# A change to a kernel

A Trainium2 kernel in Tile for eight cores. Each change is traced through the code before it is run; then its result is given, and at the end why.

## The inputs

From the reference program:

~~~python
D_MODEL = 1024
BATCH = 1
SEQ = 256
DEPTH = 2
DEC_BATCH = 1
DEC_SEQ = 1024
PAST_LEN = 512
GRID_W = 64
MLA_HEADS = 4
QK_NOPE = 128
QK_ROPE = 64
V_HEAD = 128
Q_RANK = 256
KV_RANK = 128
MLA_WIDTH = MLA_HEADS * V_HEAD
CONV_GROUPS = 4
CONV_WIDTH = 256
CONV_K = 3
CMLP_GROUPS = 4
CMLP_WIDTH = 256
CHUNK = 128
MIX_WIDTH = MLA_WIDTH + CONV_WIDTH + CMLP_WIDTH
IN_WIDTH = Q_RANK + KV_RANK + QK_ROPE + 3 * CONV_WIDTH + 2 * CMLP_WIDTH
N_EXPERTS = 16
EC_FACTOR = 2
EXPERT_FF = D_MODEL // 2
ROPE_BASE = 10000.0
EPS = 1e-6
Q_BLOCK = 128
kernel_name = "hybrid_mla_conv_gmlp_ec_diffusion_step"
_drawn_inputs = setup_float32
def setup_float32(seed: int = 0) -> dict:
    key = jax.random.key(0)
    ks = jax.random.split(key, 26)
    f32 = jnp.float32
    def nrm(k, shape, scale):
        return jax.random.normal(k, shape, f32) * scale
    return {
        "x_prompt": nrm(ks[0], (BATCH, SEQ, D_MODEL), 1.0),
        "x_sample": nrm(ks[1], (DEC_BATCH, DEC_SEQ, D_MODEL), 1.0),
        "cache_ckv": nrm(ks[2], (DEC_BATCH, DEPTH, PAST_LEN, KV_RANK), 1.0),
        "cache_krope": nrm(ks[3], (DEC_BATCH, DEPTH, PAST_LEN, QK_ROPE), 1.0),
        "c": nrm(ks[4], (DEC_BATCH, D_MODEL), 1.0),
        "c_ctx": nrm(ks[5], (D_MODEL,), 1.0),
        "w_ada": nrm(ks[6], (DEPTH, D_MODEL, 6 * D_MODEL), 0.5 * D_MODEL ** -0.5),
        "b_ada": nrm(ks[7], (DEPTH, 6 * D_MODEL), 0.02),
        "norm1_g": 1.0 + nrm(ks[8], (DEPTH, D_MODEL), 0.05),
        "norm2_g": 1.0 + nrm(ks[9], (DEPTH, D_MODEL), 0.05),
        "w_in": nrm(ks[10], (DEPTH, D_MODEL, IN_WIDTH), D_MODEL ** -0.5),
        "q_norm_g": 1.0 + nrm(ks[11], (DEPTH, Q_RANK), 0.05),
        "kv_norm_g": 1.0 + nrm(ks[12], (DEPTH, KV_RANK), 0.05),
        "w_uq": nrm(ks[13], (DEPTH, Q_RANK, MLA_HEADS * (QK_NOPE + QK_ROPE)), Q_RANK ** -0.5),
        "w_ukv": nrm(ks[14], (DEPTH, KV_RANK, MLA_HEADS * (QK_NOPE + V_HEAD)), KV_RANK ** -0.5),
        "conv_w": nrm(ks[15], (DEPTH, CONV_K, CONV_WIDTH), CONV_K ** -0.5),
        "spatial_w": nrm(ks[16], (DEPTH, CMLP_GROUPS, CHUNK, CHUNK), CHUNK ** -0.5),
        "spatial_b": 1.0 + nrm(ks[17], (DEPTH, CMLP_GROUPS, CHUNK), 0.1),
        "w_out": nrm(ks[18], (DEPTH, MIX_WIDTH, D_MODEL), MIX_WIDTH ** -0.5),
        "w_router": nrm(ks[19], (DEPTH, D_MODEL, N_EXPERTS), D_MODEL ** -0.5),
        "w_gate": nrm(ks[20], (DEPTH, N_EXPERTS, D_MODEL, EXPERT_FF), D_MODEL ** -0.5),
        "w_up": nrm(ks[21], (DEPTH, N_EXPERTS, D_MODEL, EXPERT_FF), D_MODEL ** -0.5),
        "w_down": nrm(ks[22], (DEPTH, N_EXPERTS, EXPERT_FF, D_MODEL), EXPERT_FF ** -0.5),
        "final_norm_g": 1.0 + nrm(ks[23], (D_MODEL,), 0.05),
    }
def setup_float32(seed=0):
    import zlib
    import numpy as np
    out = dict(_drawn_inputs(seed))
    spreads = {}
    factors = {'cache_ckv': 7.129, 'cache_krope': 8.0, 'norm2_g': 3.54, 'q_norm_g': 8.0}
    for name, (base, spread) in spreads.items():
        noise = np.random.default_rng([zlib.crc32(name.encode()), seed]).standard_normal(out[name].shape)
        drawn = base * np.exp(spread * noise) if base else spread * noise
        out[name] = __import__('jax').numpy.asarray(drawn.astype(out[name].dtype))
    for name, factor in factors.items():
        out[name] = (out[name] * factor).astype(out[name].dtype)
    return out
def setup_inputs():
    return {k: jnp.asarray(v).astype(jnp.bfloat16) for k, v in setup_float32(0).items()}
~~~

## The kernel

This version passes the check below. Parts that the changes do not touch are left out, as marked.

~~~python
import math
import numpy as np
from concourse import bass, mybir
F32 = mybir.dt.float32
BF = mybir.dt.bfloat16
FH = mybir.dt.float16
FR = mybir.dt.float32r
AF = mybir.ActivationFunctionType
OP = mybir.AluOpType
AX = mybir.AxisListType
RG = [list(range(8))]
SHARD = ("core_a", "core_b", "hbm")
EPS = 1e-6
SCALE = 192 ** -0.5
NT = 160
# ... lines 16 to 53 left out
def kernel(tc, ins, outs):
# ... lines 55 to 59 left out
    with ExitStack() as st:
        cst = st.enter_context(tc.tile_pool(name="cst", bufs=1))
        wp = st.enter_context(tc.tile_pool(name="wp", bufs=1))
        ap_ = st.enter_context(tc.tile_pool(name="act", bufs=1))
        sm = st.enter_context(tc.tile_pool(name="small", bufs=2))
# ... lines 65 to 72 left out
        def A(ph, shape, dt, name, bufs=1, at=None, grp=None):
            key = (ph, name)
            if key not in offs:
                n = int(np.prod(shape[1:])) * (4 if dt == F32 else 2)
                n = (n + 127) // 128 * 128
                if at is not None:
                    offs[key] = offs[(ph, at)] if isinstance(at, str) else at
                else:
                    offs[key] = cur[grp or ph]
                    cur[grp or ph] += n * bufs
            return ar.tile(shape, dt, tag=f"{ph}_{name}", name=f"{ph}_{name}", bufs=bufs, offset=offs[key])
        V, S, G, T, SY = nc.vector, nc.scalar, nc.gpsimd, nc.tensor, nc.sync
        def P1(shape, name, dt=F32):
            return ps.tile(shape, dt, tag="p1", name=name)
        def P2(shape, name, dt=F32):
            return ps2.tile(shape, dt, tag="p2", name=name)
        def mm(out, pairs):
            n = len(pairs)
            for i, (l, r) in enumerate(pairs):
                T.matmul(out, lhsT=l, rhs=r, start=(i == 0), stop=(i == n - 1))
        def split(hi, lo, src):
            S.copy(hi, src)
            V.tensor_tensor(lo, src, hi, op=OP.subtract)
# ... lines 96 to 111 left out
        xT = cst.tile([128, 8, NT], F32, name="xT")
# ... lines 113 to 124 left out
        ctab = cst.tile([128, 162], F32, name="ctab")
        ident = com[:, 0:128]
# ... lines 127 to 140 left out
        identh = cst.tile([128, 128], FH, name="identh")
# ... lines 142 to 144 left out
        goneb = cst.tile([4, 256], BF, name="goneb")
# ... lines 146 to 160 left out
        vT = cst.tile([128, 128], F32, name="vT")
# ... lines 162 to 168 left out
        cview = ce[:].rearrange("p (s k) -> p k s", s=2)
        V.tensor_copy(cr[:, :, 0:2], cview)
        V.tensor_tensor(cr[:, :, 2:4], cview, cr[:, :, 0:2], op=OP.subtract)
# ... lines 172 to 178 stand in the diff
        V.tensor_copy(vT[:, 16:32], aps[:, 12:28])
        xpp = P1([128, 8, 32], "xpp", BF)
        for k in range(8):
            T.transpose(xpp[:, k, :], xp_in[:, k * 128:(k + 1) * 128], identb[0:32, 0:32])
# ... lines 183 to 189 left out
        mods = []
        def modulation(l, wa):
            mp = P1([128, 6, 4], "mp")
            for c in range(6):
                mm(mp[:, c, :], [(wa[:, k, c * 128:(c + 1) * 128], cr[:, k, :]) for k in range(8)])
            mh = sm.tile([128, 6, 2], F32, tag="mh", name="mh")
# ... lines 196 to 213 left out
        def gather(dst, src, pat):
            with tc.collective(replica_groups=RG, shared_outs=[dst[:]], sems=1) as cc:
                (recv,) = cc.sems
                inc = cc.remote_dma_broadcast_einops(dst[:], src[:], remote_sem=recv, repeat=pat)
                cc.wait_inc(recv, inc, acquire=[dst[:]])
        def a2a(dst, src, pat):
            with tc.collective(replica_groups=RG, shared_outs=[dst[:]], sems=1) as cc:
                (recv,) = cc.sems
                inc = cc.remote_dma_broadcast_einops(dst[:], src[:], remote_sem=recv, rearrange=pat)
# ... lines 223 to 226 left out
            r = sm.tile([128, width], F32, tag="rstd", name="rstd")
# ... lines 228 to 230 left out
        def rstd_rows(srcs, n, width):
            sq = ap_.tile([128, len(srcs), width], FR, tag=f"sq{len(srcs)}", name="sq")
            for i, s_ in enumerate(srcs):
                S.activation(sq[:, i, :], s_, AF.Square)
            return rstd_of([(onesf[:], sq[:, i, :]) for i in range(len(srcs))], n, width)
# ... lines 236 to 278 stand in the diff
                return hf, hh, hl, h16
        def rotcols(dst, src):
            d = dst.rearrange("p k (b a c) -> p k b a c", b=2, a=2)
            s = src.rearrange("p k (b a c) -> p k b a c", b=2, a=2)
# ... lines 283 to 285 left out
        def load_mixer(l, gate=None):
            w = {}
            w["uq"] = wp.tile([128, 2, 768], BF, tag="w_uq", name=f"w_uq{l}")
            w["ukv"] = wp.tile([128, 1024], BF, tag="w_ukv", name=f"w_ukv{l}")
            w["ck"] = wp.tile([128, 4, 128], BF, tag="ck", name=f"ck{l}")
# ... lines 291 to 293 left out
            def load(t, src, g=None):
                if g is not None:
                    first = t
                    while len(first.shape) > 2:
                        first = first[:, 0]
                    G.tensor_copy(first[0:1, 0:1], g)
                SY.dma_start(t, src)
            def small(g):
                load(w["uq"][:], ins["w_uq"][l].rearrange("(k p) c -> p k c", p=128), g)
                load(w["ukv"][:], ins["w_ukv"][l], g)
                load(w["ck"][:], ins["cache_ckv"][0, l].rearrange("(j p) c -> p j c", p=128), g)
                load(w["ckr"][:], ins["cache_krope"][0, l].rearrange("(j p) c -> p j c", p=128), g)
# ... lines 306 to 318 stand in the diff
            G.tensor_copy(w["kr"][:, :, 0:64], w["in"][:, :, 384:448])
            rotcols(w["kr"][:, :, 64:128], w["in"][:, :, 384:448])
        def prep_mixer(l, w):
            ckr, spw = w["ckr"], w["spw"]
            w["qr"] = wp.tile([128, 4, 2, 128], BF, tag="w_qr", name=f"w_qr{l}")
            for h in range(4):
                cols = w["uq"][:, :, h * 192 + 128:h * 192 + 192]
                G.tensor_copy(w["qr"][:, h, :, 0:64], cols)
                rotcols(w["qr"][:, h, :, 64:128], cols)
            tp = P1([128, 4, 128], "tpk", BF)
# ... lines 329 to 332 left out
            tp = P1([128, 4, 128], "tpc", BF)
# ... lines 334 to 343 left out
            w["spT"] = wp.tile([128, 4, 160], BF, tag="spT", name=f"spT{l}")
# ... lines 345 to 351 left out
            w["sb"] = wp.tile([4, 160], BF, tag="sb", name=f"sb{l}")
# ... lines 353 to 364 left out
        vpid = nc.vector.partition_id()
        def mixer(l, w, md, nm, after_send):
            hf, hh, hl, h16 = nm.finish(md["sh1"])
            allt = slice(0, NT)
            def proj(out, wcols, cols=allt):
                mm(out, [p for k in range(8) for p in
                         ((wcols(k), hh[:, k, cols]), (wcols(k), hl[:, k, cols]))])
            def proj1(out, wcols, cols=allt):
                mm(out, [(wcols(k), h16[:, k, cols]) for k in range(8)])
            def wi(c0, n=128):
                return lambda k: w["in"][:, k, c0:c0 + n]
            E = A("m", [128, 528], FH, "E")
            kk = P1([128, 2, 256], "kk")
# ... lines 378 to 383 stand in the diff
            rt = A("m", [128, 128], F32, "rt")
            V.tensor_tensor(rt[:], kk[:, 1, 0:128], csT, op=OP.mult)
            rt2 = A("m", [64, 128], F32, "rt2")
# ... lines 387 to 390 left out
            tp = P1([128, 128], "tpn", FH)
# ... lines 392 to 398 left out
            px = P1([128, 2, 256], "pxc")
            for j in range(2):
                proj1(px[:, j, 0:NT], wi(960 + 128 * j))
# ... lines 402 to 412 stand in the diff
            S.copy(E[:, 448:512].rearrange("p (j c) -> p j c", j=2), pv[:])
# ... lines 414 to 428 stand in the diff
            for h in range(4):
                mm(qn[:, h, 0:NT], [(w["uq"][:, j, h * 192:h * 192 + 128], c_[:, j, :])
                                    for j in range(2) for c_ in (cqh, cql)])
# ... lines 432 to 444 left out
            q1 = A("m", [128, 4, NT], BF, "q1")
# ... lines 446 to 452 left out
            qlh = A("m", [128, 4, NT], BF, "qlh")
            qll = A("m", [128, 4, NT], BF, "qll")
# ... lines 455 to 457 left out
            vsh = A("m", [128, 256], FH, "vsh")
# ... lines 459 to 462 left out
            uT = A("m", [128, 2, NT], F32, "uT")
            S.copy(uT[:], pu[:, :, 0:NT])
            pb = P1([128, 2, 256], "pb")
            for j in range(2):
                proj1(pb[:, j, 0:NT], wi(448 + 128 * j))
            gb = A("m", [128, 2, NT], F32, "gb")
            S.copy(gb[:], pb[:, :, 0:NT])
# ... lines 470 to 477 stand in the diff
                for c in range(2):
# ... lines 479 to 592 stand in the diff
                for i in range(2):
                    d0 = (2 * dd + i) * 128
                    mm(po[:, i, 0:NT], [(w["out"][:, k, d0:d0 + 128], m_[:, k, :]) for k in (4, 5, 6, 7, 0, 1, 2, 3)
                                        for m_ in (mixh, mixl)])
                for i in range(2):
                    k = 2 * dd + i
                    for s, (a, b) in enumerate(((0, 128), (128, 160))):
                        V.scalar_tensor_tensor(xT[:, k, a:b], po[:, i, a:b], md["g1"][:, k, s:s + 1], xT[:, k, a:b],
# ... lines 601 to 607 stand in the diff
            mm(lg[0:32, 1, :], [(h_[:, k, 128:160], w["rt"][:, k, :]) for k in range(8) for h_ in (hh, hl)])
            L = A("e", [128, 2, 16], F32, "L")
            Lk = A("e", [128, 2, 16], F32, "Lk", grp="z")
# ... lines 611 to 622 left out
            for i in range(3):
                dst = Lb[:].rearrange("p t (S i e) -> p t S i e", S=8, i=3)[:, :, :, i, :]
                src = L[:].rearrange("p t (S e) -> p t S e", S=8)
# ... lines 626 to 645 left out
            HP = wp.tile([32, 8, 1024], FH, tag="w_out", name="HP")
# ... lines 647 to 669 left out
            def before(dst, row, col, j, n):
                a, b = j * 128, (j + 1) * 128
                if j:
                    V.tensor_scalar(dst[:, 0:a], row[:, 0:a], col, None, op0=OP.is_lt)
                V.scalar_tensor_tensor(dst[:, a:b], row[:, a:b], col, tie, op0=OP.subtract, op1=OP.is_le)
                if b < n:
# ... lines 676 to 682 stand in the diff
            def rank(e):
                pk = P1([128, 8], "pk")
                T.matmul(pk[:], lhsT=onesb[:], rhs=zerob[:, 0:8], start=True, stop=False)
# ... lines 686 to 696 left out
            def dispatch(e):
                px = P2([128, 8, 128], "px")
                for d in range(8):
# ... lines 700 to 706 stand in the diff
                    S.copy(Ap[:, e, :], pp[:])
                prk = P1([32, 2, 8], "prk")
# ... lines 709 to 715 stand in the diff
                                     start=False, stop=(e == 1 and j == 1 and r_ == 7))
                rcp = A("e", [32, 2, 8], F32, "rcp")
                V.tensor_copy(rcp[:], prk[:])
                OHp = A("e", [32, 8, 2, 32], FH, "OHp")
# ... lines 720 to 733 stand in the diff
                    pg = P1([128, 2, 256], "pg")
                    pu = P1([128, 2, 256], "puu")
                    for p_, w_ in ((pg, wg), (pu, wu)):
                        for i in range(2):
                            m0 = (2 * mh + i) * 128
                            mm(p_[:, i, 0:NT], [(w_[:, k, m0:m0 + 128], xg[:, e, k, :]) for k in range(8)])
                    t = A("e", [128, 2, NT], F32, "sig", bufs=2, grp="y")
                    V.tensor_scalar(t[:], pg[:, :, 0:NT], -40.0, None, op0=OP.max)
                    S.activation(t[:], t[:], AF.Exp, scale=-1.0)
                    S.activation(t[:], t[:], AF.Ln, bias=1.0)
# ... lines 744 to 772 stand in the diff
                CW = A("e", [128, 16, 128], FH, "CW", at="Gt")
                CWp = A("e", [32, 16, 32], FH, "CWp", grp="z")
                for e in range(16):
                    V.tensor_scalar(CW[:, e, :], iotah[:], rg[:, e // 2, e % 2:e % 2 + 1], Lk[:, 0, e:e + 1],
                                    op0=OP.is_equal, op1=OP.mult)
                CWv = CWp[:].rearrange("p (r e) c -> p r e c", e=2)
                for e in range(2):
# ... lines 780 to 810 stand in the diff
            for dd in range(4):
                pq = P1([128, 2, NT], "pq")
                T.matmul(pq[:].rearrange("p d t -> p (d t)"), lhsT=onesb[:], rhs=zerob[:], start=True, stop=False)
# ... lines 814 to 830 stand in the diff
                gather_expert(1, dd, True)
                pq = acc[dd]
                for i in range(2):
                    k = 2 * dd + i
                    for s, (a, b) in enumerate(((0, 128), (128, 160))):
# ... lines 836 to 851 stand in the diff
            g = EG[0:1, 0, 0:1]
            wa = wp.tile([128, 8, 768], BF, tag="wada", name="wada1")
            W[0]["load_out"](g)
            W[0]["load"](wa[:], ins["w_ada"][1].rearrange("(k p) c -> p k c", p=128), g)
            WE[0] = load_experts(0, W[0]["load"], g)
            W.append(wa)
# ... lines 858 to 874 stand in the diff
        YP = wp.tile([32, 8, 1024], BF, tag="w_out", name="YP")
        yn = [ap_.tile([128, 512], BF, tag=t, name=f"yn{i}") for i, t in enumerate(("hh", "sq8"))]
        ynp = ap_.tile([32, 1024], BF, tag="h16", name="ynp")
        for i in range(2):
            for q in (2 * i, 2 * i + 1):
                ks = slice(2 * q, 2 * q + 2)
# ... lines 881 to 889 left out
        with tc.collective(replica_groups=RG, shared_outs=[YG[0][:], YG[1][:], YP[:]], sems=3) as cc:
            prs = [(YG[0], yn[0]), (YG[1], yn[1]), (YP, ynp)]
# ... lines 892 to 899 left out
~~~

## The check

Each version is built for the chip and then run in the instruction-level simulator with its race detector on. The run must end, and the outputs must be finite and agree with the reference within bounds. A version can fail by a data race, a semaphore race, a deadlock, NaN or inf, wrong values, a read of memory that it has not written, or a refusal by the build. The simulator fills memory that was never written with NaN and refuses most reads of bytes that still belong to an earlier tile. Tile gives a tile its slot at its first write; tiles of one tag take their slots in the order in which the code first writes them, while other ready work may be reordered; a deadlock over slots is found when the kernel is built. The race detector takes semaphore waits and drains, with what follows from them, as order. Queue order serves between TensorE's matmuls and transposes, except in the row-tile case below; on another engine it does not order a compute instruction's write after an earlier compute instruction's read, whatever the distance. It also counts as data races, when nothing orders them, two engines on one PSUM bank and 32-partition quadrant, reads included; two matmuls from different row tiles of one tiling mode into one bank and quadrant; and two Pool instructions in which different Q7 cores both read or both write the same 16 partitions, the cores being counted from each operand's start partition. A wait on an engine's compute instruction covers its earlier compute instructions. Most reads of SBUF or PSUM bytes last written under another tensor's name are refused, padding included.

## Change 1, to the kernel above

~~~diff
--- before.py
+++ after.py
@@ -172,7 +172,8 @@
         xps = P1([128, 8, 128], "xps", BF)
         for k in range(8):
             T.transpose(xps[:, k, :], xs_in[:, k * 128:(k + 1) * 128], identb[:])
-        V.tensor_copy(xT[:, :, 0:128], xps[:])
+        for i in range(2):
+            (S.copy if i else V.tensor_copy)(xT[:, 4 * i:4 * i + 4, 0:128], xps[:, 4 * i:4 * i + 4, :])
         aps = P1([128, 28], "aps", BF)
         T.transpose(aps[:], arows[:], identb[0:28, 0:28])
         V.tensor_copy(vT[:, 56:68], aps[:, 0:12])
@@ -236,43 +237,26 @@
         class Norm:
             def __init__(self, Gm):
                 self.Gm = Gm
-                self.r = None
                 self.sq = ap_.tile([128, 8, NT], FR, tag="sq8", name="sq8")
                 self.hf = ap_.tile([128, 8, NT], F32, tag="hf", name="hf")
             def feed(self, k):
                 S.activation(self.sq[:, k, :], xT[:, k, :], AF.Square)
                 for s, (a, b) in enumerate(((0, 128), (128, 160))):
-                    G.tensor_scalar(self.hf[:, k, a:b], xT[:, k, a:b], self.Gm[:, k, s:s + 1], None, op0=OP.mult)
-            def feed_all(self):
-                for i in range(2):
-                    S.activation(self.sq[:, 4 * i:4 * i + 4, :], xT[:, 4 * i:4 * i + 4, :], AF.Square)
-                r = self.rstd()
-                for i in range(2):
-                    V.tensor_tensor(self.hf[:, 4 * i:4 * i + 4, :], xT[:, 4 * i:4 * i + 4, :],
-                                    r[:].unsqueeze(1).broadcast_to([128, 4, NT]), op=OP.mult)
-                self.r = r
+                    V.tensor_scalar(self.hf[:, k, a:b], xT[:, k, a:b], self.Gm[:, k, s:s + 1], None, op0=OP.mult)
             def rstd(self):
                 return rstd_of([(onesf[:], self.sq[:, k, :]) for k in range(8)], 1024, NT)
             def finish(self, sh):
-                pre = self.r is not None
-                r = None if pre else self.rstd()
+                r = self.rstd()
                 hf = self.hf
                 hh = ap_.tile([128, 8, NT], BF, tag="hh", name="hh")
                 hl = ap_.tile([128, 8, NT], BF, tag="hl", name="hl")
                 h16 = ap_.tile([128, 8, NT], FH, tag="h16", name="h16")
                 for q in range(4):
                     ks = slice(2 * q, 2 * q + 2)
-                    if not pre:
-                        V.tensor_tensor(hf[:, ks, :], hf[:, ks, :], r[:].unsqueeze(1).broadcast_to([128, 2, NT]),
-                                        op=OP.mult)
+                    V.tensor_tensor(hf[:, ks, :], hf[:, ks, :], r[:].unsqueeze(1).broadcast_to([128, 2, NT]), op=OP.mult)
                     for s, (a, b) in enumerate(((0, 128), (128, 160))):
-                        if pre:
-                            for k in (2 * q, 2 * q + 1):
-                                V.tensor_scalar(hf[:, k, a:b], hf[:, k, a:b], self.Gm[:, k, s:s + 1], sh[:, k, s:s + 1],
-                                                op0=OP.mult, op1=OP.add)
-                        else:
-                            V.tensor_tensor(hf[:, ks, a:b], hf[:, ks, a:b],
-                                            sh[:, ks, s:s + 1].broadcast_to([128, 2, b - a]), op=OP.add)
+                        V.tensor_tensor(hf[:, ks, a:b], hf[:, ks, a:b], sh[:, ks, s:s + 1].broadcast_to([128, 2, b - a]),
+                                        op=OP.add)
                     S.copy(hh[:, ks, :], hf[:, ks, :])
                     (V if q % 2 else G).tensor_tensor(hl[:, ks, :], hf[:, ks, :], hh[:, ks, :], op=OP.subtract)
                     (G if q % 2 else S).tensor_copy(h16[:, ks, :], hf[:, ks, :]) if q % 2 else S.copy(h16[:, ks, :], hf[:, ks, :])
@@ -306,13 +290,17 @@
                 load(w["spw"][:], ins["spatial_w"][l].rearrange("g p q -> p g q"), g)
                 load(w["rt"][:], ins["w_router"][l].rearrange("(k p) c -> p k c", p=128), g)
             def out(g):
+                w["out"] = wp.tile([128, 8, 1024], BF, tag="w_out", name=f"w_out{l}")
                 load(w["out"][:], ins["w_out"][l].rearrange("(k p) c -> p k c", p=128), g)
             w["in"] = wp.tile([128, 8, 1728], BF, tag="w_in", name=f"w_in{l}")
             src = ins["w_in"][l].rearrange("(k p) c -> p k c", p=128)
-            for i, (a, b) in enumerate(((256, 448), (704, 1216), (0, 256), (1216, 1728), (448, 704))):
-                load(w["in"][:, :, a:b], src[:, :, a:b], gate if i > 1 else None)
-            w["out"] = wp.tile([128, 8, 1024], BF, tag="w_out", name=f"w_out{l}")
-            w["load_small"], w["load_out"], w["load"] = small, out, load
+            def cols(parts, g):
+                for a, b in parts:
+                    load(w["in"][:, :, a:b], src[:, :, a:b], g)
+            def rest(g):
+                cols(((1216, 1728), (448, 704)), g)
+            cols(((0, 448), (704, 1216)), gate)
+            w["load_small"], w["load_out"], w["load"], w["load_rest"] = small, out, load, rest
             return w
         def prep_kr(l, w):
             w["kr"] = wp.tile([128, 8, 128], BF, tag="w_kr", name=f"w_kr{l}")
@@ -378,6 +366,10 @@
             proj(kk[:, 0, 0:NT], wi(256))
             proj(kk[:, 1, 0:NT], lambda k: w["kr"][:, k, :])
             r = rstd_rows([kk[:, 0, 0:NT]], 128, NT)
+            cq = P1([128, 2, 256], "cq")
+            for j in range(2):
+                proj(cq[:, j, 0:NT], wi(128 * j))
+            rq = rstd_rows([cq[:, 0, 0:NT], cq[:, 1, 0:NT]], 256, NT)
             ckf = A("m", [128, NT], F32, "ckf")
             V.scalar_tensor_tensor(ckf[:], kk[:, 0, 0:NT], vT[:, 72 + l:73 + l], r[:], op0=OP.mult, op1=OP.mult)
             S.copy(E[:, 0:160], ckf[:])
@@ -402,11 +394,9 @@
             z = A("m", [128, 2, 164], F32, "z")
             V.tensor_tensor(z[:, :, 1:129], px[:, :, 0:128], gc[:, :, 0:128], op=OP.mult)
             V.tensor_tensor(z[:, :, 131:163], px[:, :, 128:160], gc[:, :, 128:160], op=OP.mult)
-            zh = E[:, 512:520].rearrange("p (j c) -> p j c", j=2)
-            zl = E[:, 520:528].rearrange("p (j c) -> p j c", j=2)
-            for i, c in enumerate((1, 128, 131, 162)):
-                V.tensor_copy(zh[:, :, i:i + 1], z[:, :, c:c + 1])
-                V.tensor_tensor(zl[:, :, i:i + 1], z[:, :, c:c + 1], zh[:, :, i:i + 1], op=OP.subtract)
+            ze = E[:, 512:528].bitcast(F32).rearrange("p (j c) -> p j c", j=2)
+            V.tensor_copy(ze[:, :, 0:2], z[:, :, 1:129:127])
+            V.tensor_copy(ze[:, :, 2:4], z[:, :, 131:163:31])
             pv = P1([128, 2, 32], "pvp")
             for j in range(2):
                 proj1(pv[:, j, :], wi(1472 + 128 * j), slice(128, 160))
@@ -414,15 +404,11 @@
             EG = A("m", [128, 8, 528], FH, "EG")
             gather(EG, E, "R p c -> S p R c")
             after_send(EG)
-            cq = P1([128, 2, 256], "cq")
-            for j in range(2):
-                proj(cq[:, j, 0:NT], wi(128 * j))
-            r = rstd_rows([cq[:, 0, 0:NT], cq[:, 1, 0:NT]], 256, NT)
             cqf = A("m", [128, 2, NT], F32, "cqf")
             cqh = A("m", [128, 2, NT], BF, "cqh")
             cql = A("m", [128, 2, NT], BF, "cql")
             for j in range(2):
-                V.scalar_tensor_tensor(cqf[:, j, :], cq[:, j, 0:NT], vT[:, 68 + 2 * l + j:69 + 2 * l + j], r[:],
+                V.scalar_tensor_tensor(cqf[:, j, :], cq[:, j, 0:NT], vT[:, 68 + 2 * l + j:69 + 2 * l + j], rq[:],
                                        op0=OP.mult, op1=OP.mult)
             split(cqh[:], cql[:], cqf[:])
             qn = P2([128, 4, 256], "qn")
@@ -470,8 +456,31 @@
             mixh = A("m", [128, 8, NT], BF, "mixh")
             mixl = A("m", [128, 8, NT], BF, "mixl")
             PT = wp.tile([128, 12, 512], FH, tag="w_in", name="PT")
-            for h in range(4):
-                qs = slice(0, 128)
+            lat = A("m", [128, 4, NT], FH, "lat")
+            def softmax(parts, Pt, tag):
+                n = len(parts)
+                mx = sm.tile([128, 4], F32, tag="mx", name="mx")
+                for i, (p_, _) in enumerate(parts):
+                    V.reduce_max(mx[:, i:i + 1], p_, axis=AX.X)
+                if n > 1:
+                    V.tensor_tensor(mx[:, 2:3], mx[:, 0:1], mx[:, 1:2], op=OP.max)
+                    top = mx[:, 2:3]
+                else:
+                    top = mx[:, 0:1]
+                V.tensor_scalar(mx[:, 3:4], top, -SCALE, None, op0=OP.mult)
+                su = sm.tile([128, 4], F32, tag="su", name="su")
+                for i, (p_, cs) in enumerate(parts):
+                    S.activation(Pt[:, cs], p_, AF.Exp, bias=mx[:, 3:4], scale=SCALE, accum_out=su[:, i:i + 1])
+                tot = su[:, 0:1]
+                if n > 1:
+                    V.tensor_tensor(su[:, 2:3], su[:, 0:1], su[:, 1:2], op=OP.add)
+                    tot = su[:, 2:3]
+                V.reciprocal(su[:, 3:4], tot)
+                dg = sm.tile([128, 128], FH, tag=f"dg{tag}", name="dg")
+                V.tensor_scalar(dg[:], ident, su[:, 3:4], None, op0=OP.mult)
+                return dg
+            qs = slice(0, 128)
+            def scores(h):
                 sc = P1([128, 512], "sc")
                 mm(sc[:], [(qlh[:, h, qs], w["ckT"][:]), (qll[:, h, qs], w["ckT"][:]), (q1[:, h, qs], w["krT"][:])])
                 so = P2([128, 2, 512], "so")
@@ -479,114 +488,122 @@
                     rs = slice(4 * c, 4 * c + 4)
                     kh, kr = EG[:, rs, 0:128], EG[:, rs, 160:288]
                     mm(so[:, c, :], [(qlh[:, h, qs], kh), (qll[:, h, qs], kh), (q1[:, h, qs], kr)])
-                mx = sm.tile([128, 4], F32, tag="mx", name="mx")
-                V.reduce_max(mx[:, 0:1], so[:].rearrange("p a b -> p (a b)"), axis=AX.X)
-                V.reduce_max(mx[:, 1:2], sc[:], axis=AX.X)
-                V.tensor_tensor(mx[:, 2:3], mx[:, 0:1], mx[:, 1:2], op=OP.max)
-                V.tensor_scalar(mx[:, 3:4], mx[:, 2:3], -SCALE, None, op0=OP.mult)
                 Pm = A("m", [128, 1536], FH, "Pm", bufs=2, at="qt")
-                su = sm.tile([128, 4], F32, tag="su", name="su")
-                S.activation(Pm[:, 0:512], sc[:], AF.Exp, bias=mx[:, 3:4], scale=SCALE, accum_out=su[:, 0:1])
-                S.activation(Pm[:, 512:1536], so[:].rearrange("p a b -> p (a b)"), AF.Exp, bias=mx[:, 3:4],
-                             scale=SCALE, accum_out=su[:, 1:2])
-                V.tensor_tensor(su[:, 2:3], su[:, 0:1], su[:, 1:2], op=OP.add)
-                V.reciprocal(su[:, 3:4], su[:, 2:3])
-                dg = sm.tile([128, 128], FH, tag="dg", name="dg")
-                V.tensor_scalar(dg[:], ident, su[:, 3:4], None, op0=OP.mult)
+                dg = softmax([(sc[:], slice(0, 512)), (so[:].rearrange("p a b -> p (a b)"), slice(512, 1536))], Pm, "s")
+                return Pm, dg
+            def latent(h, Pm, dg):
+                hs = slice(h * 128, (h + 1) * 128)
                 for j in range(3):
                     tp = P1([128, 4, 128], "pt")
                     for i in range(4):
                         mm(tp[:, i, :], [(Pm[:, (4 * j + i) * 128:(4 * j + i + 1) * 128], dg[:])])
-                    (S.copy if j % 2 else V.tensor_copy)(PT[:, 4 * j:4 * j + 4, h * 128:(h + 1) * 128], tp[:])
-            la = P1([128, 512], "la")
-            mm(la[:], [(w["ck"][:, j, :] if j < 4 else EG[:, j - 4, 320:448], PT[:, j, :]) for j in range(12)])
-            lat = A("m", [128, 4, NT], FH, "lat")
-            S.copy(lat[:, :, 0:128], la[:].rearrange("p (h q) -> p h q", h=4))
-            ckp = A("m", [128, 2, 256], FH, "ckp")
-            for i, c0 in enumerate((0, 160)):
-                G.tensor_copy(ckp[:, i, :].rearrange("p (r c) -> p r c", r=8), EG[:, :, c0 + 128:c0 + 160])
-            cpn = P1([128, 4, 128], "cpn", FH)
-            for j in range(2):
-                T.transpose(cpn[:, j, :], ckp[:, 0, j * 128:(j + 1) * 128], identh[:])
-            for j in range(2):
-                T.transpose(cpn[:, 2 + j, 0:64], ckp[0:64, 1, j * 128:(j + 1) * 128], identh[0:64, 0:64])
-            cp = A("m", [128, 4, 128], BF, "cp")
-            S.copy(cp[:, 0:2, :], cpn[:, 0:2, :])
-            S.copy(cp[:, 2:4, 0:64], cpn[:, 2:4, 0:64])
-            SY.dma_start(outs[2][0, l].rearrange("(j p) c -> p j c", p=128), cp[:, 0:2, :])
-            SY.dma_start(outs[3][0, l].rearrange("(j p) c -> p j c", p=128), cp[:, 2:4, 0:64])
-            sp_ = P1([128, 256], "sp_")
-            qps = slice(128, 160)
-            qpk = A("m", [128, 3, 128], BF, "qpk")
-            for i, t_ in enumerate((qlh, qll, q1)):
-                G.tensor_copy(qpk[:, i, :].rearrange("p (h q) -> p h q", h=4), t_[:, :, qps])
-            mm(sp_[:], [(qpk[:, 0, :], ckp[:, 0, :]), (qpk[:, 1, :], ckp[:, 0, :]), (qpk[:, 2, :], ckp[:, 1, :])])
-            mx = sm.tile([128, 4], F32, tag="mx", name="mxp")
-            V.reduce_max(mx[:, 0:1], sp_[:], axis=AX.X)
-            V.tensor_scalar(mx[:, 3:4], mx[:, 0:1], -SCALE, None, op0=OP.mult)
-            Pp = A("m", [128, 256], FH, "Pp")
-            su = sm.tile([128, 4], F32, tag="su", name="sup")
-            S.activation(Pp[:], sp_[:], AF.Exp, bias=mx[:, 3:4], scale=SCALE, accum_out=su[:, 0:1])
-            V.reciprocal(su[:, 3:4], su[:, 0:1])
-            dg = sm.tile([128, 128], FH, tag="dg", name="dgp")
-            V.tensor_scalar(dg[:], ident, su[:, 3:4], None, op0=OP.mult)
-            tp = P1([128, 2, 128], "ptp")
-            for j in range(2):
-                mm(tp[:, j, :], [(Pp[:, j * 128:(j + 1) * 128], dg[:])])
-            PTp = A("m", [128, 2, 128], FH, "PTp")
-            S.copy(PTp[:], tp[:])
-            lp = P1([128, 128], "lp")
-            mm(lp[:], [(cp[:, j, :], PTp[:, j, :]) for j in range(2)])
-            S.copy(lat[:, :, 128:160], lp[:].rearrange("p (h q) -> p h q", h=4))
-            ao = P2([128, 4, 256], "ao")
-            for h in range(4):
-                wv = w["ukv"][:, h * 256 + 128:h * 256 + 256]
-                mm(ao[:, h, 0:NT], [(wv, lat[:, h, :])])
-            split(mixh[:, 0:4, :], mixl[:, 0:4, :], ao[:, :, 0:NT])
-            zp = A("m", [128, 10, 8], F32, "zp")
-            V.memset(zp[:], 0.0)
-            V.tensor_tensor(zp[:, 1:9, :], EG[:, :, 512:520], EG[:, :, 520:528], op=OP.add)
-            prv = zp[:, bass.ds(vpid, 1), :].rearrange("p o (j c) -> p (o j) c", j=2)
-            nxt = zp[:, bass.ds(vpid + 2, 1), :].rearrange("p o (j c) -> p (o j) c", j=2)
-            V.tensor_copy(z[:, :, 0:1], prv[:, :, 1:2])
-            V.tensor_copy(z[:, :, 130:131], prv[:, :, 3:4])
-            V.tensor_copy(z[:, :, 129:130], nxt[:, :, 0:1])
-            V.tensor_copy(z[:, :, 163:164], nxt[:, :, 2:3])
-            mf = A("m", [128, 2, NT], F32, "mf")
-            cv = A("m", [128, 2, 162], F32, "cv")
-            for j in range(2):
-                def cw(t_):
-                    i = 74 + (3 * l + t_) * 2 + j
-                    return vT[:, i:i + 1]
-                V.tensor_scalar(cv[:, j, :], z[:, j, 1:163], cw(1), None, op0=OP.mult)
-                V.scalar_tensor_tensor(cv[:, j, :], z[:, j, 0:162], cw(0), cv[:, j, :], op0=OP.mult, op1=OP.add)
-                V.scalar_tensor_tensor(cv[:, j, :], z[:, j, 2:164], cw(2), cv[:, j, :], op0=OP.mult, op1=OP.add)
-            V.tensor_tensor(mf[:, :, 0:128], cv[:, :, 0:128], gb[:, :, 0:128], op=OP.mult)
-            V.tensor_tensor(mf[:, :, 128:160], cv[:, :, 130:162], gb[:, :, 128:160], op=OP.mult)
-            split(mixh[:, 4:6, :], mixl[:, 4:6, :], mf[:])
-            vch = A("m", [128, 2, 128], FH, "vch")
-            vc = A("m", [128, 2, 128], FH, "vc")
-            for i in range(2):
-                src = EG[:, :, 448 + i * 32:480 + i * 32]
-                d = vch[:, i, :].rearrange("p (r c) -> p r c", r=4)
-                V.tensor_scalar(d, src[:, 0:4, :], ctab[:, 160:161], None, op0=OP.mult)
-                V.scalar_tensor_tensor(vc[:, i, :].rearrange("p (r c) -> p r c", r=4), src[:, 4:8, :],
-                                       ctab[:, 161:162], d, op0=OP.mult, op1=OP.add)
-            tv = P1([128, 2, 128], "tv", FH)
-            for i in range(2):
-                T.transpose(tv[:, i, :], vc[:, i, :], identh[:])
-            vpn = A("m", [128, 2, 128], FH, "vpn")
-            S.copy(vpn[:], tv[:])
-            mp = P1([128, 2, 256], "mixp")
-            for g in range(4):
-                j, o = g // 2, (g % 2) * 64
-                gs = slice(g * 64, g * 64 + 64)
-                mm(mp[o:o + 64, j, 0:128], [(vsh[:, gs], w["spT"][:, g, 0:128]), (goneb[:, gs], w["sb"][:, 0:128])])
-                mm(mp[o:o + 64, j, 128:160], [(vpn[:, j, o:o + 64], w["spT"][:, g, 128:160]),
-                                              (goneb[:, gs], w["sb"][:, 128:160])])
-            cf = A("m", [128, 2, NT], F32, "mf")
-            V.tensor_tensor(cf[:], mp[:, :, 0:NT], uT[:], op=OP.mult)
-            split(mixh[:, 6:8, :], mixl[:, 6:8, :], cf[:])
+                    (V.tensor_copy if j == 1 else S.copy)(PT[:, 4 * j:4 * j + 4, hs], tp[:])
+                la = P1([128, 128], "la")
+                mm(la[:], [(w["ck"][:, j, :] if j < 4 else EG[:, j - 4, 320:448], PT[:, j, hs]) for j in range(12)])
+                S.copy(lat[:, h, 0:128], la[:])
+            def values(h0):
+                ao = P1([128, 2, 256], "ao")
+                for i in range(2):
+                    c0 = (h0 + i) * 256 + 128
+                    mm(ao[:, i, 0:NT], [(w["ukv"][:, c0:c0 + 128], lat[:, h0 + i, :])])
+                split(mixh[:, h0:h0 + 2, :], mixl[:, h0:h0 + 2, :], ao[:, :, 0:NT])
+            def prompt_scores():
+                ckp = A("m", [128, 2, 256], FH, "ckp")
+                for i, c0 in enumerate((0, 160)):
+                    G.tensor_copy(ckp[:, i, :].rearrange("p (r c) -> p r c", r=8), EG[:, :, c0 + 128:c0 + 160])
+                cpn = P1([128, 4, 128], "cpn", FH)
+                for j in range(2):
+                    T.transpose(cpn[:, j, :], ckp[:, 0, j * 128:(j + 1) * 128], identh[:])
+                for j in range(2):
+                    T.transpose(cpn[:, 2 + j, 0:64], ckp[0:64, 1, j * 128:(j + 1) * 128], identh[0:64, 0:64])
+                cp = A("m", [128, 4, 128], BF, "cp")
+                S.copy(cp[:, 0:2, :], cpn[:, 0:2, :])
+                S.copy(cp[:, 2:4, 0:64], cpn[:, 2:4, 0:64])
+                SY.dma_start(outs[2][0, l].rearrange("(j p) c -> p j c", p=128), cp[:, 0:2, :])
+                SY.dma_start(outs[3][0, l].rearrange("(j p) c -> p j c", p=128), cp[:, 2:4, 0:64])
+                sp_ = P1([128, 256], "sp_")
+                qps = slice(128, 160)
+                qpk = A("m", [128, 3, 128], BF, "qpk")
+                for i, t_ in enumerate((qlh, qll, q1)):
+                    G.tensor_copy(qpk[:, i, :].rearrange("p (h q) -> p h q", h=4), t_[:, :, qps])
+                mm(sp_[:], [(qpk[:, 0, :], ckp[:, 0, :]), (qpk[:, 1, :], ckp[:, 0, :]), (qpk[:, 2, :], ckp[:, 1, :])])
+                Pp = A("m", [128, 256], FH, "Pp")
+                dg = softmax([(sp_[:], slice(0, 256))], Pp, "p")
+                return Pp, dg, cp
+            def prompt_latent(Pp, dg, cp):
+                tp = P1([128, 2, 128], "ptp")
+                for j in range(2):
+                    mm(tp[:, j, :], [(Pp[:, j * 128:(j + 1) * 128], dg[:])])
+                PTp = A("m", [128, 2, 128], FH, "PTp")
+                S.copy(PTp[:], tp[:])
+                lp = P1([128, 128], "lp")
+                mm(lp[:], [(cp[:, j, :], PTp[:, j, :]) for j in range(2)])
+                S.copy(lat[:, :, 128:160], lp[:].rearrange("p (h q) -> p h q", h=4))
+            def convolution():
+                zp = A("m", [128, 10, 8], F32, "zp")
+                V.memset(zp[:], 0.0)
+                V.tensor_copy(zp[:, 1:9, :], EG[:, :, 512:528].bitcast(F32))
+                prv = zp[:, bass.ds(vpid, 1), :].rearrange("p o (j c) -> p (o j) c", j=2)
+                nxt = zp[:, bass.ds(vpid + 2, 1), :].rearrange("p o (j c) -> p (o j) c", j=2)
+                V.tensor_copy(z[:, :, 0:1], prv[:, :, 1:2])
+                V.tensor_copy(z[:, :, 130:131], prv[:, :, 3:4])
+                V.tensor_copy(z[:, :, 129:130], nxt[:, :, 0:1])
+                V.tensor_copy(z[:, :, 163:164], nxt[:, :, 2:3])
+                mf = A("m", [128, 2, NT], F32, "mf")
+                cv = A("m", [128, 2, 162], F32, "cv")
+                for j in range(2):
+                    def cw(t_):
+                        i = 74 + (3 * l + t_) * 2 + j
+                        return vT[:, i:i + 1]
+                    tap = A("m", [128, 162], F32, "tap", bufs=2)
+                    G.tensor_scalar(cv[:, j, :], z[:, j, 1:163], cw(1), None, op0=OP.mult)
+                    for t_ in (0, 2):
+                        G.tensor_scalar(tap[:], z[:, j, t_:t_ + 162], cw(t_), None, op0=OP.mult)
+                        G.tensor_tensor(cv[:, j, :], cv[:, j, :], tap[:], op=OP.add)
+                G.tensor_tensor(mf[:, :, 0:128], cv[:, :, 0:128], gb[:, :, 0:128], op=OP.mult)
+                G.tensor_tensor(mf[:, :, 128:160], cv[:, :, 130:162], gb[:, :, 128:160], op=OP.mult)
+                S.copy(mixh[:, 4:6, :], mf[:])
+                G.tensor_tensor(mixl[:, 4:6, :], mf[:], mixh[:, 4:6, :], op=OP.subtract)
+            def gated():
+                vch = A("m", [128, 2, 128], FH, "vch")
+                vc = A("m", [128, 2, 128], FH, "vc")
+                for i in range(2):
+                    src = EG[:, :, 448 + i * 32:480 + i * 32]
+                    d = vch[:, i, :].rearrange("p (r c) -> p r c", r=4)
+                    d2 = vc[:, i, :].rearrange("p (r c) -> p r c", r=4)
+                    G.tensor_scalar(d, src[:, 0:4, :], ctab[:, 160:161], None, op0=OP.mult)
+                    G.tensor_scalar(d2, src[:, 4:8, :], ctab[:, 161:162], None, op0=OP.mult)
+                    G.tensor_tensor(d2, d2, d, op=OP.add)
+                tv = P1([128, 2, 128], "tv", FH)
+                for i in range(2):
+                    T.transpose(tv[:, i, :], vc[:, i, :], identh[:])
+                vpn = A("m", [128, 2, 128], FH, "vpn")
+                S.copy(vpn[:], tv[:])
+                mp = P1([128, 2, 256], "mixp")
+                for g in range(4):
+                    j, o = g // 2, (g % 2) * 64
+                    gs = slice(g * 64, g * 64 + 64)
+                    mm(mp[o:o + 64, j, 0:128], [(vsh[:, gs], w["spT"][:, g, 0:128]), (goneb[:, gs], w["sb"][:, 0:128])])
+                    mm(mp[o:o + 64, j, 128:160], [(vpn[:, j, o:o + 64], w["spT"][:, g, 128:160]),
+                                                  (goneb[:, gs], w["sb"][:, 128:160])])
+                cf = A("m", [128, 2, NT], F32, "cf")
+                V.tensor_tensor(cf[:], mp[:, :, 0:NT], uT[:], op=OP.mult)
+                S.copy(mixh[:, 6:8, :], cf[:])
+                G.tensor_tensor(mixl[:, 6:8, :], cf[:], mixh[:, 6:8, :], op=OP.subtract)
+            s0 = scores(0)
+            pr_ = prompt_scores()
+            s1 = scores(1)
+            latent(0, *s0)
+            convolution()
+            s2 = scores(2)
+            prompt_latent(*pr_)
+            latent(1, *s1)
+            gated()
+            s3 = scores(3)
+            values(0)
+            latent(2, *s2)
+            latent(3, *s3)
+            values(2)
             nm2 = Norm(md["G2"])
             for dd in range(4):
                 po = P1([128, 2, 256], "po")
@@ -601,7 +618,7 @@
                                                op0=OP.mult, op1=OP.add)
                     nm2.feed(k)
             return nm2
-        def moe(l, w, we, md, nm, after_a2a, nextG):
+        def moe(l, w, we, md, nm, after_first, after_a2a, nextG):
             hf, hh, hl, h16 = nm.finish(md["sh2"])
             lg = P1([128, 2, 16], "lg")
             mm(lg[:, 0, :], [(h_[:, k, 0:128], w["rt"][:, k, :]) for k in range(8) for h_ in (hh, hl)])
@@ -676,7 +693,7 @@
                     V.tensor_scalar(dst[:, b:n], row[:, b:n], col, None, op0=OP.is_le)
             OH = A("e", [128, 2, 8, 128], FH, "OH", grp="y")
             ye = A("e", [128, 2, 1024], FH, "ye", grp="z")
-            yps = [A("e", [32, 1024], FH, f"yp{e}", grp="z") for e in range(2)]
+            yp = A("e", [64, 1024], FH, "yp", grp="z")
             rx = A("e", [128, 8, 4], F32, "rx", grp="z")
             V.memset(rx[:], 0.0)
             xg = A("e", [128, 2, 8, NT], FH, "xg", grp="y")
@@ -700,7 +717,7 @@
                     mm(px[:, d, :], [(HG[:, j, d * 128:(d + 1) * 128], OH[:, e, j, :]) for j in range(8)])
                     if d % 4 == 3:
                         (S.copy if d == 3 else V.tensor_copy)(xg[:, e, d - 3:d + 1, 0:128], px[:, d - 3:d + 1, :])
-            def prompt():
+            def prompt_rank():
                 for e in range(2):
                     pp = P1([128, 256], "pp")
                     mm(pp[:], [(sel6[:, e, :], a6[:, :, 128:160])])
@@ -709,7 +726,7 @@
                 T.matmul(prk[:].rearrange("p e r -> p (e r)"), lhsT=onesb[:, 0:32], rhs=zerob[:, 0:16], start=True, stop=False)
                 for e in range(2):
                     for j in range(2):
-                        Gp = A("e", [128, 256], BF, "Gp", bufs=2)
+                        Gp = A("e", [128, 256], BF, "Gp", bufs=4)
                         before(Gp, Ap[:, e, :], ac[:, 8 + j, e:e + 1], j, 256)
                         for r_ in range(8):
                             T.matmul(prk[:, e, r_:r_ + 1], lhsT=Gp[:, r_ * 32:(r_ + 1) * 32], rhs=onesb[:, 0:1],
@@ -720,14 +737,16 @@
                 for e in range(2):
                     V.tensor_tensor(OHp[:, :, e, :], iotah[0:32, 0:32].unsqueeze(1).broadcast_to([32, 8, 32]),
                                     rcp[:, e, :].unsqueeze(2).broadcast_to([32, 8, 32]), op=OP.is_equal)
+                G.tensor_copy(rx[0:32, :, 2:4], rcp[:].rearrange("p e r -> p r e"))
+                return OHp
+            def prompt_dispatch(OHp):
                 pxp = P1([128, 8, 2, 32], "pxp")
                 for d in range(8):
                     mm(pxp[:, d].rearrange("p e c -> p (e c)"),
                        [(HP[:, j, d * 128:(d + 1) * 128], OHp[:, j].rearrange("p e c -> p (e c)")) for j in range(8)])
                 S.copy(xg[:, :, :, 128:160], pxp[:].rearrange("p d e c -> p e d c"))
-                G.tensor_copy(rx[0:32, :, 2:4], rcp[:].rearrange("p e r -> p r e"))
             hids = []
-            def ffn(e):
+            def ffn(e, between=None):
                 wg, wu, wd = we[e]
                 hid = A("e", [128, 4, NT], FH, f"hid{e}", grp="y")
                 for mh in range(2):
@@ -744,29 +763,34 @@
                     S.activation(t[:], t[:], AF.Exp, scale=-1.0)
                     V.tensor_tensor(t[:], pg[:, :, 0:NT], t[:], op=OP.mult)
                     V.tensor_tensor(hid[:, 2 * mh:2 * mh + 2, :], pu[:, :, 0:NT], t[:], op=OP.mult)
+                    if between and not mh:
+                        between()
                 hids.append(hid)
             def down(e):
                 py = P2([128, 2, 512], "py")
                 for c in range(2):
                     mm(py[:, c, :], [(hids[e][:, k, 0:128], we[e][2][:, k, c * 512:(c + 1) * 512]) for k in range(4)])
                     (V.tensor_copy if c else S.copy)(ye[:, e, c * 512:(c + 1) * 512], py[:, c, :])
-                pyp = P2([32, 2, 512], "pyp")
+            def down_prompt():
+                pyp = P2([64, 2, 512], "pyp")
+                for e in range(2):
+                    for c in range(2):
+                        mm(pyp[32 * e:32 * e + 32, c, :],
+                           [(hids[e][:, k, 128:160], we[e][2][:, k, c * 512:(c + 1) * 512]) for k in range(4)])
                 for c in range(2):
-                    mm(pyp[:, c, :], [(hids[e][:, k, 128:160], we[e][2][:, k, c * 512:(c + 1) * 512]) for k in range(4)])
-                    (V.tensor_copy if c else S.copy)(yps[e][:, c * 512:(c + 1) * 512], pyp[:, c, :])
+                    (V.tensor_copy if c else S.copy)(yp[:, c * 512:(c + 1) * 512], pyp[:, c, :])
             def share(e):
                 yh = [wp.tile([128, 8, 512], FH, tag=t, name=f"YE{e}{t}") for t in (("wg0", "wu0"), ("wd0", "wada"))[e]]
+                prs = [(yh[0][:], ye[:, e, 0:512]), (yh[1][:], ye[:, e, 512:1024])]
                 if e:
-                    yp = A("e", [32, 8, 1024], FH, "YP1", at=0)
-                else:
-                    yp = wp.tile([32, 8, 1024], FH, tag="w_out", name="YP0")
-                prs = [(yh[0][:], ye[:, e, 0:512]), (yh[1][:], ye[:, e, 512:1024]), (yp[:], yps[e][:])]
+                    yh.append(wp.tile([64, 8, 1024], FH, tag="w_out", name="YPG"))
+                    prs.append((yh[2][:], yp[:]))
                 with tc.collective(replica_groups=RG, shared_outs=[d_ for d_, _ in prs], sems=3) as cc:
                     incs = [cc.remote_dma_broadcast_einops(d_, s_, remote_sem=cc.sems[i], repeat="R p c -> S p R c")
                             for i, (d_, s_) in enumerate(prs)]
                     for i, (d_, s_) in enumerate(prs):
                         cc.wait_inc(cc.sems[i], incs[i], acquire=[d_])
-                return yh, yp
+                return yh
             def selection():
                 rg = A("e", [128, 8, 4], F32, "rg", grp="z")
                 a2a(rg, rx, "R p S f -> S p R f")
@@ -780,31 +804,35 @@
                     V.tensor_tensor(CWv[:, :, e, :], iotah[0:32, 0:32].unsqueeze(1).broadcast_to([32, 8, 32]),
                                     rg[0:32, :, 2 + e:3 + e].broadcast_to([32, 8, 32]), op=OP.is_equal)
                 V.tensor_tensor(CWp[:], CWp[:], Lk[0:32, 1, :].unsqueeze(2).broadcast_to([32, 16, 32]), op=OP.mult)
-                CG = A("e", [128, 16, 128], FH, "CG", grp="z")
-                CP = A("e", [32, 16, 32], FH, "CP", grp="z")
+                return CW, CWp
+            CG = A("e", [128, 16, 128], FH, "CG", grp="z")
+            CP = A("e", [64, 8, 32], FH, "CP", grp="z")
+            def selection_T(CW, CWp):
                 for i in range(2):
                     tg = P1([128, 8, 128], "tg", FH)
                     for j in range(8):
                         T.transpose(tg[:, j, :], CW[:, 8 * i + j, :], identh[:])
                     S.copy(CG[:, 8 * i:8 * i + 8, :], tg[:])
-                tp = P1([32, 16, 32], "tpp", FH)
-                for j in range(16):
-                    T.transpose(tp[:, j, :], CWp[:, j, :], identh[0:32, 0:32])
+                tp = P1([64, 8, 32], "tpp", FH)
+                for j in range(8):
+                    T.transpose(tp[:, j, :], CWp[:, 2 * j:2 * j + 2, :].rearrange("p e c -> p (e c)"), identh[0:32, 0:32])
                 S.copy(CP[:], tp[:])
-                return CG, CP
             rows(0)
+            OHp = prompt_rank()
             rank(0)
             rows(1)
             dispatch(0)
-            prompt()
+            prompt_dispatch(OHp)
             rank(1)
             ffn(0)
             dispatch(1)
-            CG, CP = selection()
+            sel = selection()
             down(0)
             YE = [share(0)]
-            ffn(1)
+            after_first(YE[0][1])
+            ffn(1, lambda: selection_T(*sel))
             down(1)
+            down_prompt()
             YE.append(share(1))
             nm2 = Norm(nextG)
             acc = []
@@ -814,17 +842,17 @@
                 acc.append(pq)
             def gather_expert(e, dd, last):
                 pq = acc[dd]
-                yh, yp = YE[e]
+                yh = YE[e]
                 for i in range(2):
                     d = 2 * dd + i
                     cs = slice((d % 4) * 128, (d % 4) * 128 + 128)
                     for r_ in range(8):
                         T.matmul(pq[:, i, 0:128], lhsT=yh[d // 4][:, r_, cs], rhs=CG[:, 2 * r_ + e, :], start=False, stop=False)
-                for i in range(2):
+                for i in range(2 if last else 0):
                     d = 2 * dd + i
                     for r_ in range(8):
-                        T.matmul(pq[:, i, 128:160], lhsT=yp[:, r_, d * 128:(d + 1) * 128], rhs=CP[:, 2 * r_ + e, :],
-                                 start=False, stop=(last and i == 1 and r_ == 7))
+                        T.matmul(pq[:, i, 128:160], lhsT=yh[2][:, r_, d * 128:(d + 1) * 128], rhs=CP[:, r_, :],
+                                 start=False, stop=(i == 1 and r_ == 7))
             for dd in range(4):
                 gather_expert(0, dd, False)
             for dd in range(4):
@@ -836,16 +864,17 @@
                         V.scalar_tensor_tensor(xT[:, k, a:b], pq[:, i, a:b], md["g2"][:, k, s:s + 1], xT[:, k, a:b],
                                                op0=OP.mult, op1=OP.add)
                     nm2.feed(k)
-            after_a2a(YE[1][0][1])
+            after_a2a(YE[1][1])
             return nm2
-        nm = Norm(None)
-        nm.feed_all()
+        W = [load_mixer(0, None), None]
         modulation(0, wa0)
-        nm.Gm = mods[0]["G1"]
+        nm = Norm(mods[0]["G1"])
+        for k in range(8):
+            nm.feed(k)
         g0 = mods[0]["sh1"][0:1, 0, 0:1]
-        W = [load_mixer(0, g0), None]
         late_tables(g0)
         W[0]["load_small"](g0)
+        W[0]["load_rest"](g0)
         WE = [None, None]
         prep_kr(0, W[0])
         def send0(EG):
@@ -858,17 +887,20 @@
             prep_mixer(0, W[0])
         nm = mixer(0, W[0], mods[0], nm, send0)
         modulation(1, W[2])
-        def a2a0(RV):
-            g = RV[0:1, 0, 0:1]
-            W[1] = load_mixer(1)
+        def first0(Y):
+            W[1] = load_mixer(1, Y[0:1, 0, 0:1])
+            prep_kr(1, W[1])
+        def a2a0(Y):
+            g = Y[0:1, 0, 0:1]
             W[1]["load_small"](g)
+            W[1]["load_rest"](g)
             W[1]["load_out"](g)
             WE[1] = load_experts(1, W[1]["load"], g)
-            prep_kr(1, W[1])
-        nm = moe(0, W[0], WE[0], mods[0], nm, a2a0, mods[1]["G1"])
+        nop = lambda Y: None
+        nm = moe(0, W[0], WE[0], mods[0], nm, first0, a2a0, mods[1]["G1"])
         nm = mixer(1, W[1], mods[1], nm, lambda EG: prep_mixer(1, W[1]))
         fg = vT[:, 48:56].unsqueeze(2).broadcast_to([128, 8, 2])
-        nm = moe(1, W[1], WE[1], mods[1], nm, lambda RV: None, fg)
+        nm = moe(1, W[1], WE[1], mods[1], nm, nop, nop, fg)
         r = nm.rstd()
         yT = ap_.tile([128, 8, NT], BF, tag="hl", name="yT")
         YG = [wp.tile([128, 8, 512], BF, tag=t, name=f"YG{i}") for i, t in enumerate(("wg0", "wu0"))]
~~~

### Trace

1. The hunks, in order.
- xT: the copy of `xps` is split between V (k 0-3) and S (k 4-7).
- Norm: `feed_all` goes; `feed` scales on V; `finish` keeps one path.
- Loads: `w["out"]` is created in `out`; `w_in` comes in parts (`cols`, `load_rest`).
- mixer head: `cq` and `rq` move before the gather. E columns 512:528 carry fp32 bits.
- Attention becomes functions: tags `mx`, `su`, `dgs`, `dgp`, PSUM `la`, `ao`; convolution and gating go mostly to Pool; new `tap`, `cf`.
- moe: prompt split into rank and dispatch; `Gp` bufs 4; `yp` [64,1024]; `CP` [64,8,32]; `share(0)` has two pairs, `share(1)` three; `selection_T` runs inside `ffn(1)`.
- Driver: `first0`, `a2a0`, and the order of loading.

2. `xps` is [128, 8, 128] BF: 8·128·2 = 2048 bytes, exactly one bank. V reads bytes 0-1023 and S 1024-2047, in all quadrants. Can the two reads collide? The Trainium skill's PSUM page says that ScalarE and VectorE reads of one bank and quadrant collide even at disjoint columns. The copies name one tensor, and Tile serializes any same-bank pair of two engines within a tensor, so a semaphore stands between them. Closed, at the price of the intended overlap.

3. Norm. `Norm(mods[0]["G1"])` now follows `modulation(0, wa0)`, so `Gm` exists before `feed`. hf = x·G for k 0..7 over 0:128 and 128:160, then r, then the shift: the same product as before. The last call passes `fg` [128,8,2], indexed `[:, k, s:s+1]`, s = 0, 1. In bounds.

4. `w_in` columns: (0,448), (704,1216), then (1216,1728), (448,704): all 1728, each once. `prep_kr` reads 384:448, in the first part. On layer 0 the rest is loaded before `mixer`; on layer 1 `a2a0` loads it before `mixer(1, ...)`. Does `w["out"]` exist before use? On layer 0 `W[0]["load_out"](g)` follows the gather and precedes the `po` loop; on layer 1 `a2a0` does it. The first writes of tag `w_out` run w_out0, HP, YPG, w_out1, HP, YPG, YP, each after the earlier tile's last reader in code. No slot cycle.

5. `first0` runs after `share(0)`. Its w_in1 takes the slot of `HG`, whose last read is in `dispatch(1)`. The gate reads `Y[0:1,0,0:1]` of the wu0 tile, acquired by the collective. Could Pool, held in `prep_kr` for that data, block a peer? Each core's `share(0)` sends precede that wait in code, so no core needs a send that lies behind its own wait. No cycle.

6. Halo. `z[:, :, 1:129:127]` gives columns 1 and 128; `131:163:31` gives 131 and 162. `E[:, 512:528]` is 16 halves = 32 bytes = 8 fp32 = 2·4, all written. Byte 1024 of the row is a multiple of 4, and EG's row step of 528 halves is 264 fp32, whole. The receiver copies 8 fp32 per rank into `zp[:, 1:9, :]`, with ranks 0 and 9 left at zero by the memset. Some 16-bit halves look like fp16 NaN. Does anything compute on them as FH? The readers of EG take 0:128, 128:160, 160:288, 288:320, 320:448, 448:512; only the bitcast reads 512:528. The values stay finite as fp32.

7. `cq` in PSUM lives across the gather. `acc` holds four P1 tiles at once, so the pool has at least four slots. kk, a sum tile, cq and another sum tile can fill four; kk leaves after `ckf` and the rope products. The readers of `cq` need `rq` and `vT`, not EG, so its release does not hang on the exchange. The two `rstd` tiles alive together, r and rq, fit bufs 2, as the one from `finish` has been consumed by then.

8. Attention order: s0, prompt_scores, s1, latent 0, convolution, s2, prompt_latent, latent 1, gated, s3, values 0, latents 2 and 3, values 2. `Pm` and `dgs` have two slots: s2 takes slot 0 after latent(0), s3 takes slot 1 after latent(1). `dgp` has its own tag, so the prompt's diagonal does not take a slot from the heads. `softmax` with two parts takes the max of columns 0 and 1; with one part it uses column 0; columns 2 and 3 are written before being read. PT is read only at `hs`, which the same `latent(h)` wrote for all 12 blocks. `values(0)` reads lat heads 0 and 1, columns 0:160: 0:128 from latents 0 and 1, 128:160 from `prompt_latent`, all earlier. `values(2)` likewise.

9. `ao` is 2·256·4 = 2048 bytes, one bank. The i=1 start clears bits, not data, and group 0 is already complete. Fine.

10. Pool operands: z, cv, tap, gb, mf, EG, ctab, vT are all SBUF; `mp` stays on V. All start at partition 0, so each Q7 core meets its own 16 partitions. `tap` is rewritten at t_=2 after its add; Tile tracks that write-after-read. mixl reads mixh from S, a tracked dependency. Sum checked: cv = z1·w1 + z0·w0 + z2·w2.

11. `pyp` [64,2,512] spans two banks; e=0 writes partitions 0-31, e=1 32-63. The skill makes the zero region bank × written quadrants, so e=1's start leaves e=0's bits alone. K is 128 in both, so no different row tiles. V and S then copy different banks.

12. Are rows of yp and CP aligned? yp row 32e+c is expert e's slot c. `CWp[:, 2j:2j+2, :]` flattened is [32, 64] with column 32e+c, transposed to CP rows 32e+c at j. The matmul over K=64 with `yh[2][:, r_, ...]` sums both experts of rank r_ once, only when `last`. The K=64 operands start at partition 0, with no second 64-row tile beside them. Correct.

13. `down_prompt` reads wd0 before `share(1)` takes tags wd0 and wada. `share(0)` takes wg0 and wu0 after ffn(0). One of its three semaphores stays unused, with no wait on it. `CW` at "Gt" lives until `selection_T`; `rank` has ended by then.

14. `prompt_rank` now runs before rows(1) and rank(0); it reads a6, sel6, ac, Ap. The definitions of `rows` and `ac` are left out, so whether they precede cannot be shown; the printed lines raise no conflict. rx is zeroed before its new write, and `a2a` follows.

15. Space: m gains cf 1280 + tap 2·768 = 2816 bytes; e gains 1024 for Gp; z drops 2048 for yp and 512 for CP; the YP1 overlay goes. The total cannot be formed.

16. Nothing traced ends in a fault. The riskiest new access is the fp32 halo carried through the FH exchange, closed by `EG[:, :, 512:528].bitcast(F32)` being its only reader; next is the bank shared in `xps`, closed by Tile's same-bank ordering. The left-out arena and `rows` lines keep some doubt. A pass is forecast.

Verdict before the run: it passes the check (chance of passing: 76 in 100).

### Result

The version produced NaN or inf.

~~~text
concourse.bass_interp.WorkerFailure: Worker process crashed during simulation: 4 (exit code 1), 5 (exit code 1), 8 (exit code 1)
Worker 4 raised bass_rust.NonfiniteError: m_E_374 has 36 nan elements, 0.05326704545454545%
(The other workers' errors are in this exception's `raised`, and on stderr.)
~~~

## Trying a fix

The message says that `m_E_374`, the tile `E`, has 36 NaN elements. Its shape is [128, 528] in FH, 67584 elements, and 36 / 67584 is the printed 0.0533%. The change's `ze = E[:, 512:528].bitcast(F32)` stores eight fp32 values per partition, whose low halves are arbitrary mantissa bits. As fp16, 1024 low halves with five random exponent bits give about 32 such patterns. `gather(EG, E, ...)` then reads all of E as FH, so these halves count as nonfinite; step 6 looked only at readers of EG. A repair can put finite fp16 numbers in the sixteen columns and keep the precision. High and low fp16 parts do both. The bitcast reader in `convolution` must add them. No other printed payload is bitcast, and the strided two-column writes can stay.

~~~diff
--- before.py
+++ after.py
@@ -395,7 +395,9 @@
             V.tensor_tensor(z[:, :, 1:129], px[:, :, 0:128], gc[:, :, 0:128], op=OP.mult)
             V.tensor_tensor(z[:, :, 131:163], px[:, :, 128:160], gc[:, :, 128:160], op=OP.mult)
-            ze = E[:, 512:528].bitcast(F32).rearrange("p (j c) -> p j c", j=2)
-            V.tensor_copy(ze[:, :, 0:2], z[:, :, 1:129:127])
-            V.tensor_copy(ze[:, :, 2:4], z[:, :, 131:163:31])
+            zh = E[:, 512:520].rearrange("p (j c) -> p j c", j=2)
+            zl = E[:, 520:528].rearrange("p (j c) -> p j c", j=2)
+            for o, ze in ((0, z[:, :, 1:129:127]), (2, z[:, :, 131:163:31])):
+                V.tensor_copy(zh[:, :, o:o + 2], ze)
+                V.tensor_tensor(zl[:, :, o:o + 2], ze, zh[:, :, o:o + 2], op=OP.subtract)
             pv = P1([128, 2, 32], "pvp")
             for j in range(2):
@@ -543,5 +545,5 @@
                 zp = A("m", [128, 10, 8], F32, "zp")
                 V.memset(zp[:], 0.0)
-                V.tensor_copy(zp[:, 1:9, :], EG[:, :, 512:528].bitcast(F32))
+                V.tensor_tensor(zp[:, 1:9, :], EG[:, :, 512:520], EG[:, :, 520:528], op=OP.add)
                 prv = zp[:, bass.ds(vpid, 1), :].rearrange("p o (j c) -> p (o j) c", j=2)
                 nxt = zp[:, bass.ds(vpid + 2, 1), :].rearrange("p o (j c) -> p (o j) c", j=2)
~~~

Every element of E is now a finite fp16 number, and the receiver's sum restores each edge value as the version before the change did. The two blocks of eight columns fill 512:528 exactly, and no buffer or tile is added. The remaining risk is a fault that this early stop hid: the overlays of `CW` and the arena, the longer Pool chain, or the new order of loads and collectives. None shows in the printed lines, so a pass is more likely. Chance of passing: 76 in 100.

The patched version passed the check.

The pass confirms that with finite fp16 words in 512:528 the nonfinite error is gone and nothing that it hid fails the check; the patched version was not run on a chip. The patch cures the fault. It gives up the exact fp32 halo, with two subtractions and an addition back. "keep the precision" is too strong: a high and a low fp16 part hold slightly less than fp32. The message does not name the raising access, so the gather is inferred.

## Why change 1 failed

The check's "NaN or inf" covers an inner tile, judged by the type under which it is accessed. Before the change, `zh` and the remainder `zl` kept these columns finite in that type.

Only the simulator's check objects to these bits; they would do no harm on a chip: E and EG have one dtype, the Trainium skill's DMA page makes copy a memcpy, and the receiver bitcasts back to F32.

The trace in hindsight. Step 6 went wrong. It raised the right question, "Does anything compute on them as FH?", but closed with "only the bitcast reads 512:528". The sender's side, `remote_dma_broadcast_einops(dst[:], src[:], ...)`, was skipped. The step assumed that only arithmetic on the words matters, although the check lists "NaN or inf" without limiting it to arithmetic or to the outputs. It had itself granted that "Some 16-bit halves look like fp16 NaN"; a count would have shown that some NaN pattern was nearly certain.

Step 16 repeated the mistake by calling the bitcast the "only reader" and resting the pass on it. The kernel before the change carried the same halo as fp16 `zh` and `zl`, a form whose purpose step 6 did not ask about; the patched version returns to it and keeps the two-column writes.

To carry over. When a change packs fp32 bits into an fp16 tile and those columns are then sent or read as fp16, check every access under the fp16 type, the transfer included, against the simulator's nonfinite test. Low mantissa words read as fp16 hit the all-ones exponent about once in 32.
